# A change to a kernel

A Trainium2 kernel in Tile. Each change is traced through the code before it is run; then its result is given, and at the end why.

## The inputs

From the reference program:

~~~python
D_MODEL = 1024
BATCH = 1
SEQ = 1024
DEPTH = 1
CHUNK = 64
N_LEFT_CHUNKS = 8
HEAD_DIM = 64
N_HEADS_A = 8
N_HEADS_B = 8
WIDTH_A = N_HEADS_A * HEAD_DIM
WIDTH_B = N_HEADS_B * HEAD_DIM
MIX_WIDTH = WIDTH_A + WIDTH_B
MAX_REL = 128
Q_BLOCK = 128
D_FF = 2816
CONV_WIDTH = 3
EPS = 1e-6
NEG_INF = -1e30
kernel_name = "hybrid_chunked_stickbreaking_convffn"
_drawn_inputs = setup_inputs
def setup_inputs(seed: int = 0) -> dict:
    key = jax.random.key(seed)
    ks = jax.random.split(key, 16)
    f32 = jnp.float32
    x = jax.random.normal(ks[0], (BATCH, SEQ, D_MODEL), f32)
    norm1_g = 1.0 + 0.02 * jax.random.normal(ks[1], (DEPTH, D_MODEL), f32)
    w_in = jax.random.normal(ks[2], (DEPTH, D_MODEL, 3 * MIX_WIDTH), f32) * D_MODEL ** -0.5
    rel_bias = 0.1 * jax.random.normal(ks[3], (DEPTH, N_HEADS_A, 2 * MAX_REL + 1), f32)
    norm_a_g = 1.0 + 0.02 * jax.random.normal(ks[4], (DEPTH, WIDTH_A), f32)
    norm_b_g = 1.0 + 0.02 * jax.random.normal(ks[5], (DEPTH, WIDTH_B), f32)
    w_out = jax.random.normal(ks[6], (DEPTH, MIX_WIDTH, D_MODEL), f32) * MIX_WIDTH ** -0.5
    norm2_g = 1.0 + 0.02 * jax.random.normal(ks[7], (DEPTH, D_MODEL), f32)
    w_ffn_in = jax.random.normal(ks[8], (DEPTH, D_MODEL, 2 * D_FF), f32) * D_MODEL ** -0.5
    conv_w = jax.random.normal(ks[9], (DEPTH, CONV_WIDTH, 2 * D_FF), f32) * CONV_WIDTH ** -0.5
    conv_b = 0.01 * jax.random.normal(ks[10], (DEPTH, 2 * D_FF), f32)
    w_ffn_out = jax.random.normal(ks[11], (DEPTH, D_FF, D_MODEL), f32) * D_FF ** -0.5
    final_g = 1.0 + 0.02 * jax.random.normal(ks[12], (D_MODEL,), f32)
    return {"x": x, "norm1_g": norm1_g, "w_in": w_in, "rel_bias": rel_bias,
            "norm_a_g": norm_a_g, "norm_b_g": norm_b_g, "w_out": w_out,
            "norm2_g": norm2_g, "w_ffn_in": w_ffn_in, "conv_w": conv_w,
            "conv_b": conv_b, "w_ffn_out": w_ffn_out, "final_g": final_g}
def setup_inputs(seed=0):
    import zlib
    import numpy as np
    out = dict(_drawn_inputs(seed))
    spreads = {}
    factors = {'norm_a_g': 5.319, 'norm_b_g': 5.129, 'norm2_g': 5.023, 'conv_b': 8.0, 'final_g': 2.887}
    for name, (base, spread) in spreads.items():
        noise = np.random.default_rng([zlib.crc32(name.encode()), seed]).standard_normal(out[name].shape)
        drawn = base * np.exp(spread * noise) if base else spread * noise
        out[name] = __import__('jax').numpy.asarray(drawn.astype(out[name].dtype))
    for name, factor in factors.items():
        out[name] = (out[name] * factor).astype(out[name].dtype)
    return out
~~~

## The kernel

This version passes the check below. Parts that the changes do not touch are left out, as marked.

~~~python
from collections import deque
from contextlib import ExitStack, contextmanager
import concourse.bass as bass
import concourse.tile as tile
from concourse import mybir
from concourse._compat import with_exitstack
from concourse.masks import make_identity, make_lower_triangular
F32 = mybir.dt.float32
F32R = mybir.dt.float32r
BF16 = mybir.dt.bfloat16
AF = mybir.ActivationFunctionType
ALU = mybir.AluOpType
AX = mybir.AxisListType
P = 128
T = 1024
D = 1024
KT = 8
G = 2
GW = 512
# ... lines 20 to 24 left out
RING = 7
POOL_I = (0, 3, 6)
T_SLOTS = {
    "t2": ("s0", "s1", "s2", "s3"), "t3": ("s11", "s6", "h1", "l1"), "t4": ("h2", "l2", "x4", "x5"),
}
# ... lines 30 to 36 stand in the diff
BEHIND_V = {"V": 1.0, "S": 5.0, "D": 7.0}
RATE_B, LEAD_B = 10.0, 4.0
RATES_A, LEAD_A = (11.0, 13.0, 13.0, 13.0), 6.5
LAG = 0.25
START = 8.0
SLACK = 0.6
# ... lines 43 to 46 left out
ROW_STEP = 7
PATIENCE = 12
WARM = 10
TAIL_A = (6, 8, 4)
# ... lines 51 to 57 stand in the diff
@with_exitstack
def tile_hybrid_block(
    ctx: ExitStack,
    tc: tile.TileContext,
    xT: bass.AP,
    x_rows: bass.AP,
    consts: bass.AP,
# ... lines 65 to 70 left out
    outT: bass.AP,
):
    nc = tc.nc
    V, S, PE, GP = nc.vector, nc.scalar, nc.tensor, nc.gpsimd
    cp = ctx.enter_context(tc.tile_pool(name="cp", bufs=1))
    wp = ctx.enter_context(tc.tile_pool(name="wp", bufs=2))
    ps = ctx.enter_context(tc.tile_pool(name="ps", bufs=2, space=bass.MemoryType.PSUM))
    dp = ctx.enter_context(tc.tile_pool(name="dp", bufs=1, space=bass.MemoryType.DRAM))
    pools = {}
    @contextmanager
    def stage(name):
        with tc.tile_pool(
            name=f"{name}p", bufs=2, space=bass.MemoryType.PSUM, reuse_waits="tile"
        ) as pools["psum"]:
            with tc.tile_pool(name=f"{name}s", bufs=2, reuse_waits="tile") as pools["sbuf"]:
                yield
    def big(name):
        return pools["psum"].tile([P, 2 * GW], F32, tag="big", name=name)
    def zbank(name):
        return pools["psum"].tile([P, GW], F32, tag="z", name=name, bufs=4)
    def med(name):
        return ps.tile([P, GW], F32, tag="med", name=name)
    def pj(name):
# ... lines 94 to 103 stand in the diff
    GP.memset(ones, 1.0)
    eps = one("eps", "eps", shape=(P, 1))
    GP.memset(eps, EPS)
    def sub(out, a, b, eng=None):
        (eng or V).tensor_tensor(out=out, in0=a, in1=r32(b), op=ALU.subtract)
# ... lines 109 to 113 left out
            raw = wp.tile([P, D], F32, tag="wr", name=f"{name}_r", bufs=1)
# ... lines 115 to 120 left out
    def rows(g):
        return slice(g * GW, (g + 1) * GW)
    def mm3(outs, wh, wl, sl, mh, ml, first, last, groups=(0, 1)):
        for i, (w, t) in enumerate(((wh, mh), (wh, ml), (wl, mh))):
            for o, g in zip(outs, groups):
                PE.matmul(
                    o, w[:, sl], t[:, rows(g)],
                    start=first and i == 0, stop=last and i == 2,
                )
    def cols(k):
        return slice(k * P, (k + 1) * P)
    def root(r, sums, width):
        S.activation(r, sums, AF.Sqrt, bias=eps, scale=1.0 / width)
        V.reciprocal(r, r)
    def totals(sums, nc_, name):
        o = med(f"{name}_ms")
        for n, s in enumerate(sums):
            for c in range(nc_):
                PE.matmul(
                    o[:, 2 * c : 2 * c + 2], s[:, cols(c)], ones,
                    start=n == 0 and c == 0, stop=n == len(sums) - 1, skip_group_check=True,
                )
        return o[:, : 2 * nc_].rearrange("p (c u) -> p c u", u=2)[:, :, 0]
    def rstd(sums, c0, c1, width, rn, name):
        root(rn[:, c0:c1], totals(sums, c1 - c0, name), width)
    def across(ob, rn, c0, c1):
        for c in range(c0, c1):
            PE.transpose(ob[:, cols(c - c0)], rn[:, c : c + 1].to_broadcast([P, P]), ident)
    def spread(rn, c0, c1, rb, name):
        ob = med(f"{name}_rb")[:, : (c1 - c0) * P]
        across(ob, rn, c0, c1)
        S.copy(rb, ob)
# ... lines 153 to 157 left out
    rn3 = one("rn3", "rn3", shape=(P, 8))
    with tc.tile_pool(name="kp", bufs=2) as kp:
        def work(tag, name, dt=F32):
            return pools["sbuf"].tile([P, 2 * GW], dt, tag=tag, name=name)
        def half_work(tag, name, dt=F32, bufs=4):
            return pools["sbuf"].tile([P, GW], dt, tag=tag, name=name, bufs=bufs)
        def slot(k, name, dt=F32):
            return one(f"x{k}", name, dt, pool=cp if k < 8 else kp) if k < 8 else kp.tile(
# ... lines 166 to 196 left out
        def all_v():
# ... lines 198 to 202 left out
            def own(tag, dt=F32R, shape=(P, T)):
                return pools["sbuf"].tile(list(shape), dt, tag=tag, name=f"v_{tag}", bufs=1)
# ... lines 205 to 216 left out
            t2_low = area(wp.tile([P, D], F32R, tag="wr", name="t2l", bufs=1)) + [
                kp.tile([P, GW], F32R, tag="eb", name=f"t2l{i}") for i in range(2)
            ]
            t4_low = []
            row = area(kp.tile([P, D], F32, tag="rb", name="row", bufs=1))
# ... lines 222 to 460 left out
        class Flow:
            def __init__(self):
                self.now, self.free, self.chains = 0.0, dict.fromkeys("VSGDL", 0.0), []
            def add(self, *ops, after=(), behind=None, slack=0.0):
                c = Chain(ops, self.now + LAG + slack, after, behind, slack)
                self.chains.append(c)
                return c
            def start(self, c):
                if c.behind and not c.behind.begun or not all(a.done for a in c.after):
                    return None
                ready = max([c.t] + [a.t for a in c.after])
# ... lines 472 to 496 left out
            def emit(self, *chains):
                for c in chains:
                    while not c.done:
                        if not self.step():
                            raise RuntimeError("a chain waits for what never comes")
            def need(self, *chains):
                self.emit(*chains)
                self.now = max([self.now] + [c.t for c in chains])
# ... lines 505 to 507 left out
        def on_v(n, do, own="V"):
            return own, n / 960 + 0.075, 0.09, do
        def on_s(n, do):
            return "S", n / 1200 + 0.1, 0.1, do
# ... lines 512 to 515 left out
        class Ring:
            def __init__(self, n):
                self.users, self.last = deque([None] * n), None
            def chain(self, *ops, after=(), then=(), slack=SLACK):
# ... lines 520 to 593 left out
                        t = pools["sbuf"].tile([P, T], F32R, tag=tag, name=f"{what}_{self.n}", bufs=1)
# ... lines 595 to 597 left out
                        l = pools["sbuf"].tile([P, GW], F32R, tag="c", name=f"{what}l_{self.n}", bufs=1)
# ... lines 599 to 607 left out
        flow, raw_chains = Flow(), {}
# ... lines 609 to 661 left out
        A, B = slice(0, 64), slice(64, 128)
# ... lines 663 to 701 left out
        def project_qk(n):
            for what in ("q", "k") if n > 4 else ("k",):
# ... lines 704 to 709 left out
                for i, (g, k) in enumerate(steps):
# ... lines 711 to 722 left out
                    last = count[g] == KT
# ... lines 724 to 750 left out
        HS = (A, B)
        class BlockB:
# ... lines 753 to 792 left out
                    self.at[h] = pools["sbuf"].tile(
                        [P, T + P], F32, tag="pt", name=f"t{self.nm}_{h}"
                    )
# ... lines 796 to 805 left out
            def output(self, yy):
# ... lines 807 to 809 left out
                for j in range(nk):
                    for h in range(2):
                        off = (i + j) * P + h * 64
# ... lines 813 to 830 left out
        class BlockA:
            def __init__(self, p, i):
                self.p, self.i, self.n = p, i, p + 4
                self.nk = min(KT - i, 5)
                self.cost = self.nk / 30
                self.pr, self.chain, self.turned = [None] * 2, [None] * 2, []
            def scores(self, h):
# ... lines 838 to 840 left out
                bias, qs, nm = bias_of[p][0], cols(i), f"a{p}_{i}_{h}"
                s, mine = bigs.get(f"s{nm}")
# ... lines 843 to 847 left out
                elif nk == 1:
# ... lines 849 to 854 left out
                for o, k0, kw in regions:
                    PE.matmul(o, q[:, qs], k[:, k0 : k0 + kw], start=True, stop=False)
                    PE.matmul(o, q[:, qs], l[:, k0 : k0 + kw], start=False, stop=True)
                    flow.work(kw / 1200 + 0.03)
                bb = bias[:, h, :] if nk > 1 else bias[:, h, :P]
                if not h:
                    self.st = kp.tile([P, 6], F32, tag="st", name=f"st{nm}", bufs=4)
                st = self.st
                pr = pools["sbuf"].tile([P, 5 * P], F32, tag="ws", name=f"p{nm}", bufs=3)
# ... lines 864 to 871 left out
                def top():
                    V.tensor_reduce(
                        out=st[:, h : h + 1], in_=full, axis=AX.XY if nk == 5 else AX.X, op=ALU.max,
# ... lines 875 to 877 left out
                self.chain[h] = flow.add(
                    on_v(2 * P + 100 * (nk == 5), mask),
                    on_v(w, top),
                    on_s(w + 170, lambda: S.activation(
                        po, full, AF.Exp, bias=st[:, h : h + 1], accum_out=st[:, 2 + h : 3 + h]
                    )),
# ... lines 884 to 891 stand in the diff
                nk, nm = self.nk, f"a{self.p}_{self.i}"
                m = min(nk, 4)
                ready(self.chain[h])
                odd = self.i % 2
                if not h and not odd:
                    pts[self.p] = pools["sbuf"].tile([P, 2, 10, P], F32, tag="pt", name=f"pt{nm}", bufs=1)
                pt = self.pt = pts[self.p]
                turns = [(f"{h}", pt[:, h, 3 * odd : 3 * odd + 2 * m - 1 : 2, :], [(h, b) for b in range(m)])]
                if h and nk == 5:
                    turns.append(("2", pt[:, :, 1 if odd else 8, :], [(b, 4) for b in range(2)]))
                for name, o, parts in turns:
                    tp, mine = meds.get(f"tp{nm}_{name}")
                    for b, (src, c) in enumerate(parts):
                        PE.transpose(tp[:, cols(b)], self.pr[src][:, cols(c)], ident)
                    flow.work(0.109 * len(parts))
                    w = len(parts)
                    tp = tp[:, : w * P].rearrange("p (b c) -> p b c", c=P)
                    mine.append(flow.add(on_s(w * P, lambda o=o, tp=tp: S.copy(o, tp))))
# ... lines 910 to 920 stand in the diff
                ready(*self.turned, *mate.turned)
                parts = [(i + u, pt[:, :, 2 * u : 2 * u + 2, :], slice(0, 2 * P)) for u in range(1, min(mate.nk, 4) + 1)]
                parts.append((i, pt[:, :, 0, :], slice(0, P)))
                if mate.nk == 5:
                    parts.append((i + 5, pt[:, :, 1, :], slice(P, 2 * P)))
                for j, (c, t, q) in enumerate(parts):
                    for h in range(2):
                        PE.matmul(
                            yy[HS[h], q], v[:, c * P + h * 64 : c * P + (h + 1) * 64], t[:, h],
                            start=j == 0, stop=j == len(parts) - 1, skip_group_check=True,
# ... lines 931 to 937 stand in the diff
            for c in range(4):
                PE.matmul(
                    o[:, 2 * c : 2 * c + 2], sums[:, cols(c)], ones,
                    start=c == 0, stop=True, skip_group_check=True,
                )
            flow.work(0.9)
            o = o[:, :8].rearrange("p (c u) -> p c u", u=2)[:, :, 0]
            if extra:
                op = on_v(4, lambda: V.tensor_tensor(out=out, in0=out, in1=o, op=ALU.add))
            else:
                op = on_v(4, lambda: V.tensor_copy(out, o))
            mine.append(flow.add(op, after=extra))
            return mine[0]
        def flow_root(r, after):
            return flow.add(
                on_s(1300, lambda: S.activation(r, r, AF.Sqrt, bias=eps, scale=1.0 / 512)),
                on_v(8, lambda: V.reciprocal(r, r)),
                after=after,
            )
        def flow_spread(rn, g, rb, name):
            ob, mine = meds.get(f"{name}_rb")
            across(ob, rn, 4 * g, 4 * g + 4)
            flow.work(0.44)
            mine.append(flow.add(on_s(GW, lambda: S.copy(rb, ob))))
            return mine[0]
        def prepare_b(g):
            r = rows(g)
            for i in range(4, 8):
                if g == 0:
                    yh[i], yl[i] = hpair(i, "y")
                def begin(i=i):
                    for t, x in zip(spill[i - 4], (yh[i], yl[i])):
                        nc.sync.dma_start(r32(x[:, r]), t[:, r])
                yb_chains[i, g] = flow.add(load(512, begin), after=[spilled[i - 4]])
        def out_part(wh, wl, base, d, g, name):
            o, mine = pjs.get(f"{name}_{d}_{g}")
            for k in range(base, base + 4):
# ... lines 975 to 979 left out
                if c:
                    flow.need(c)
                off = (k - base) * 256 + (d % 2) * P
                mm3([o], wh, wl, slice(off, off + P), yh[k], yl[k], k == base, k == base + 3, (g,))
# ... lines 984 to 986 left out
            x = x2[d][:, rows(g)]
            rb, rb_chains = rb_of[base]
# ... lines 989 to 1012 left out
        rb1 = kp.tile([P, T], F32, tag="rb", name="rb1", bufs=1)
        at = {"qk": -1, "av": -1}
        zs, bs = Banks(zbank, flow.need, 4), Banks(med, flow.need)
        eb_last = [None, None]
        def product(o, own, left, what, start=True):
# ... lines 1018 to 1028 left out
        def out_in_place(n, what, t, r, after):
            x = {}
            def scale():
# ... lines 1032 to 1046 left out
        def copy_chain(do, after=()):
# ... lines 1048 to 1050 left out
        def early(n):
            own = ahead[n]
# ... lines 1053 to 1115 left out
        def first_query():
            own = ahead[0]
# ... lines 1118 to 1123 left out
            for g in range(G):
                o, mine = zs.get(f"q4_{g}")
                for k in range(KT):
                    mm3([o], lead["h"], lead["l"], cols(k), hh[k], hl[k], k == 0, k == KT - 1, (g,))
                    flow.work(0.68)
                    if (g, k) == (0, 3):
                        for i in range(2):
                            ob, his = zs.get(f"rb1_ob{i}")
# ... lines 1132 to 1163 left out
        def ready(*chains):
            for c in chains:
                while not c.done or c.t > flow.now + 0.3:
                    us = next(fill, None)
                    if us is None:
                        break
                    done[0] += us
            flow.need(*chains)
        def need(n):
            advance()
            while n not in qk_chains:
                c = next(fill)
                if c is not None:
                    done[0] += c
                advance()
            if n not in v_of:
                raise RuntimeError("v was not asked for")
# ... lines 1181 to 1187 left out
        def finish_b(n, y):
            gain, parts = c1(C_GY + 4 + n), []
# ... lines 1190 to 1211 left out
        with stage("b"):
            b_acts = [pools["sbuf"].tile([P, T], F32, tag=f"b{i}", name=f"acts{i}", bufs=1) for i in range(3)]
            first = pools["sbuf"].tile([P, T], BF16, tag="first", name="first", bufs=1)
# ... lines 1215 to 1222 left out
            for b in range(len(items) + 3):
                cur, h = items[b] if b < len(items) else (None, 0)
                step = (RATE_B / 16 if cur else DRAIN) / (1.5 if b < 2 else 3)
                if cur:
                    n = cur.n
                    if n not in yb_of:
                        need(n)
                        ready(*qk_chains[n])
                        yb_of[n] = kp.tile([P, T], F32, tag=f"y{(0, 1, 2, 1)[n]}", name=f"y{n}", bufs=1)
                        at["qk"] = n - 1
                    cur.scores(h)
# ... lines 1234 to 1238 left out
                if ending:
                    pair, ending = ending, []
                    n = pair[0].n
                    if pair[0].i == ORDER_B[0]:
                        ready(*v_chains[n])
                    yy, mine = meds.get(f"y{pair[0].nm}")
                    i0, i1 = sorted(o.i for o in pair)
                    for o in pair:
                        o.output(yy[:, cols(o.i == i1)])
                    def copy(y=yb_of[n], yy=yy, i0=i0, i1=i1):
                        S.copy(
                            y.rearrange("p (c t) -> p c t", t=P)[:, i0 : i1 + 1 : i1 - i0, :],
                            yy[:, : 2 * P].rearrange("p (c t) -> p c t", t=P),
                        )
                    mine.append(flow.add(on_s(2 * P, copy)))
                    y_chains.setdefault(n, []).append(mine[0])
                    if pair[-1].i == ORDER_B[-1]:
# ... lines 1256 to 1258 left out
                        finish_b(n, yb_of[n])
# ... lines 1260 to 1267 left out
        a_stage = stage("a")
        a_stage.__enter__()
        blocks = [BlockA(p, i) for p in range(4) for i in range(KT)]
# ... lines 1271 to 1279 stand in the diff
            def copy():
                if i % 4 == 1:
                    yq_of[p] = kp.tile([P, GW], F32, tag="sq", name=f"yq{p}_{i}", bufs=1)
                V.tensor_tensor(
                    out=yq_of[p][:, (i % 4 - 1) * P : (i % 4 + 1) * P], in0=yy[:, : 2 * P],
                    in1=x["t"][:, : 2 * P], op=ALU.mult,
                )
# ... lines 1287 to 1290 left out
            c = fs.chain(on_s(2 * P, spread), on_v(2 * P, copy), then=yq_chains, slack=0.0)[1]
            mine.append(c)
            yq_chains[0] = c
            if i % 4 == 1:
                return
            if i == 3:
                yh[p] = kp.tile([P, T], F32R, tag=f"y{p}", name=f"yh{p}", bufs=1)
                if p < 2:
                    yl[p] = work("wq", f"yl{p}", F32R)
                else:
                    yl[p] = kp.tile([P, T], F32R, tag="v", name=f"yl{p}", bufs=4)
                if p == 0:
                    sq_of[0] = kp.tile([P, T], F32, tag="y3", name="sq_a", bufs=1)
            gain, yhr, ylr, sq = c1(C_GY + p), yh[p][:, r], yl[p][:, r], sq_of[0][:, r]
            def low():
                V.scalar_tensor_tensor(
                    out=ylr, in0=yq_of[p], scalar=gain, in1=r32(yhr), op0=ALU.mult, op1=ALU.subtract
                )
            ops = [
                on_s(GW, lambda: S.activation(yhr, yq_of[p], AF.Copy, scale=gain)),
# ... lines 1311 to 1317 stand in the diff
        for b in range(len(blocks) + 2):
            cur = blocks[b] if b < len(blocks) else None
            turning = blocks[b - 1] if 0 <= b - 1 < len(blocks) else None
            ending = blocks[b - 2] if 0 <= b - 2 < len(blocks) else None
            step = (cur.cost * RATES_A[cur.p] if cur else DRAIN) / 4
            if b == len(blocks):
                at["qk"] = 7
            if cur and cur.i == 0:
                n, p = cur.n, cur.p
                at["qk"] = n - 1
                need(n)
                ready(*qk_chains[n])
            advance()
            if cur and cur.i == 4 and cur.p < 3:
                need(cur.n + 1)
            if b in (2, 3):
                g = b - 2
                rn_chains["b", g] = flow_totals(yb_of[0][:, rows(g)], f"nb_{g}", rn2[:, 4 * g : 4 * g + 4])
                if g == 1:
                    rn_chains["b"] = flow_root(rn2, [rn_chains["b", g] for g in range(G)])
            if cur and cur.p == 0 and cur.i in (3, 6):
                load_v(cur.i // 3 + 5)
            if cur and cur.i == 2:
                if cur.p < 3:
                    load_bias(cur.p + 1)
                if cur.p == 1:
                    flow.need(rn_chains["b"])
                    rbb = kp.tile([P, T], F32, tag="v", name="rbb", bufs=4)
# ... lines 1346 to 1355 stand in the diff
                if ending and h == 0 and ending.i % 2:
                    if ending.i == 1:
                        ready(*v_chains[ending.n])
# ... lines 1359 to 1361 left out
                    for j in range(2):
                        blocks[b - 3 + j].spread(yy[:, cols(2 + j)])
# ... lines 1364 to 1371 left out
        for _ in range(TAIL_A[0]):
# ... lines 1373 to 1376 left out
        for _ in w_missed:
# ... lines 1378 to 1381 left out
        done_a = flow_root(rn3, [rn_chains["a", g] for g in range(G)])
        rba = kp.tile([P, T], F32, tag="rb", name="rba", bufs=1)
        for _ in range(TAIL_A[1]):
            next(fill, None)
        flow.need(done_a)
        rba_chains = []
        rb_of[0] = rba, rba_chains
        for g in range(G):
            for _ in range(TAIL_A[2]):
                next(fill, None)
            rba_chains.append(flow_spread(rn3, g, rba[:, rows(g)], f"na_{g}"))
        for _ in fill:
# ... lines 1394 to 1397 left out
        def norm_part(d, r, accs, pool, name):
            x2_part(x2, d, r, accs, pool, name)
        def x2_part(x2, d, r, accs, pool, name, sq=None):
            own = KT - len(accs)
            if d == 0 or d > own:
                S.activation(accs[max(d - own, 0)], x2[d][:, r], AF.Square)
            else:
                if sq is None:
                    sq = pool.tile([P, GW], F32, tag="sq", name=f"{name}_sq{d}", bufs=1)
                sq = sq[:, : r.stop - r.start]
                S.activation(sq, x2[d][:, r], AF.Square)
# ... lines 1409 to 1415 stand in the diff
            rstd(accs[g], 4 * g, 4 * g + 4, D, rn1, f"n2_{g}")
            yield
            ob = med(f"n2_{g}_rb")
            across(ob, rn1, 4 * g, 4 * g + 4)
            low = []
            for i, k in enumerate(K_ORDER[g]):
                if g == 0:
                    hp2[k] = hpair(k, "h2", H2_TAGS.get(k))
                f, (h, l) = x2[k][:, r], (t[:, r] for t in hp2[k])
                V.scalar_tensor_tensor(
                    out=f, in0=f, scalar=c1(C_G2 + k), in1=ob, op0=ALU.mult, op1=ALU.mult
# ... lines 1427 to 1431 left out
                if i == KT - 1:
# ... lines 1433 to 1438 left out
            S.copy(up_w[ct][0], up_r[ct])
        def first_low(ct):
            sub(up_w[ct][1], up_r[ct], up_w[ct][0])
# ... lines 1442 to 1448 stand in the diff
                    for ct in (0, NF):
                        nc.sync.dma_start(up_r[ct], w_up[ct])
                if g == 0 and d % 2 == 0:
# ... lines 1452 to 1459 left out
                if first is not None:
                    first_high(first)
                nc.sync.dma_start(x2_d[d][:, rows(g)], x2[d][:, rows(g)])
# ... lines 1463 to 1473 stand in the diff
        def minus(out, a, b, eng):
            eng.tensor_tensor(out=out, in0=a, in1=b, op=ALU.subtract)
        def plus(out, a, b, eng):
            eng.tensor_tensor(out=out, in0=a, in1=b, op=ALU.add)
        def piece(src, name, eng=None):
            h, l = [fp.tile([P, GW], F32R, tag=t, name=f"{name}{t}", bufs=RING) for t in ("ph", "pl")]
# ... lines 1480 to 1489 left out
        class Left:
# ... lines 1491 to 1505 left out
            def make(self, what, eng=None):
# ... lines 1507 to 1509 left out
                elif what == "s2":
                    minus(g[:, lo], v[:, lo], g[:, lo], eng or V)
                elif what == "s4":
# ... lines 1513 to 1515 left out
            def high(self, what):
                h, l = [
                    fp.tile([P, GW], F32R, tag=t, name=f"u{what}_{self.f}{t}", bufs=RING)
# ... lines 1519 to 1537 left out
        def combine_all(what):
            low = None
            for k in range(4 if what == "t4" else 0):
                minus(x2[k + 4][:, lo], x2[k + 4][:, lo], x2[k + 4][:, hi], V)
# ... lines 1542 to 1557 left out
        def product(o, f, left, what, start=True):
            wh, wl = up_p[f].pop(left)
            for k in range(4):
                bh, bl = right(what, k)
                for i, (w, t) in enumerate(((wh, bh), (wh, bl), (wl, bh))):
                    PE.matmul(
                        o, w[:, cols(k)], t, start=start and k == 0 and i == 0,
                        stop=k == 3 and i == 2, skip_group_check=True,
                    )
        class Finish:
# ... lines 1568 to 1571 left out
            def first(self, w):
# ... lines 1573 to 1575 left out
                S.activation(t, self.c[w], AF.Identity, bias=c1(C_CB + ct), scale=c1(C_W2 + ct))
            def taps(self, w):
                ct, o, t = self.ct(w), self.c[w], self.t[w]
                for lag, c in ((1, C_W1), (2, C_W0)):
                    V.scalar_tensor_tensor(
                        out=t[:, : T - lag], in0=o[:, lag:], scalar=c1(c + ct),
                        in1=t[:, : T - lag], op0=ALU.mult, op1=ALU.add,
# ... lines 1583 to 1585 left out
            def gate(self):
                V.tensor_tensor(out=self.t["v"], in0=self.t["v"], in1=self.t["g"], op=ALU.mult)
                nc.sync.dma_start(act_d[self.f], self.t["v"])
        def up_first():
            o = {(g, ct): zbank(f"u{ct}_{g}") for g in range(G) for ct in (0, NF)}
            c = {f: (at("s7", f"cg{f}"), at("s8", f"cv{f}")) for f in (0,)}
            raws = [at(t, f"up1_r{i}") for i, t in enumerate(("s9", "s10"))]
            for t, ct in zip(raws, (1, NF + 1)):
                nc.sync.dma_start(t, w_up[ct])
            load_up(2)
            w1 = [[], []]
            def weights1(n):
                w1[n] += [piece(raws[n][:, r], f"up1_{n}{i}") for i, r in enumerate(halves)]
            def plain(o, w, k, g, first, last, r=None):
                wh, wl = w
                for i, (a, t) in enumerate(((wh, 0), (wh, 1), (wl, 0))):
                    PE.matmul(
                        o, a[:, cols(k if r is None else r)], hp2[k][t][:, rows(g)],
                        start=first and i == 0, stop=last and i == 2,
                    )
# ... lines 1606 to 1612 stand in the diff
                        next(norms[1])
                    plain(o[0, ct], up_w[ct], k, 0, k == 0, k == KT - 1)
                    n += 1
                S.copy(c[0][ct // NF][:, lo], o[0, ct])
# ... lines 1617 to 1622 left out
            for i, k in enumerate(K_ORDER[1]):
                for ct in (0, NF):
                    plain(o[1, ct], up_w[ct], k, 1, i == 0, i == KT - 1)
# ... lines 1626 to 1641 left out
            def product_1(n, bank):
                os = [bank(f"u1_{n}{g}") for g in range(G)]
                for k in range(KT):
                    for g in range(G):
                        plain(os[g], w1[n][k // 4], k, g, k == 0, k == KT - 1, k % 4)
                return lambda: [S.copy(c[1][n][:, rows(g)], os[g]) for g in range(G)]
# ... lines 1648 to 1800 left out
        def prepare_down(entry):
# ... lines 1802 to 1804 left out
            a, b, nm = None, None, f"{p}_{i}"
# ... lines 1806 to 1853 left out
        ready = iter([(i, p) for _, i, p in entries])
        steps = {}
        def step_down():
            e = next(ready, None)
# ... lines 1858 to 1868 left out
        waiting = []
        def freed(i, p):
# ... lines 1871 to 1877 left out
            elif i == 5 and p in (5, 6):
# ... lines 1879 to 1890 left out
        def last_down(chunk, x2):
            accs = [
                at(where[1 + i // 2, 2 + i % 2], f"n3_acc{i}") for i in range(4)
            ]
            res = [
                at(where[7, i], f"res{i}").rearrange("p (d t) -> p d t", d=4) for i in range(2)
            ]
            sqs = [at(where[8, i], f"n3_sq{i}") for i in range(2)]
            def final(c0, c_end):
# ... lines 1900 to 1925 stand in the diff
                        todo.pop(0)
            todo = []
            for c0, c_end in LAST:
                sl = slice(c0 * P, c_end * P)
                for d in range(KT):
                    o = (med if d % 2 else pj)(f"dnl_{d}_{c0}")[:, : (c_end - c0) * P]
                    for n, f in enumerate(chunk):
                        (wh, wl), (xh, xl) = last_w[f], last_x[f]
                        for i, (w, t) in enumerate(((wh, xh), (wh, xl), (wl, xh))):
                            PE.matmul(
# ... lines 1936 to 1945 stand in the diff
                    elif d in (2, 3, 4):
                        go(1)
                todo.append(final(c0, c_end))
# ... lines 1949 to 1959 stand in the diff
                load_up(f + 2)
            left = Left(f + 1) if f + 1 < NF else None
            if left:
                def after(n):
                    pass
            else:
                for n, slot in enumerate(("wr", "h0", "s4", "s5")):
                    load_down(0, n, slot)
                def after(n):
# ... lines 1969 to 1976 left out
                    if n == 3:
                        for p, slot in zip(range(1, 5), ("x6", "x7", "x0", "x1")):
                            load_down(p, 2, slot)
                        for p, slot in zip(range(1, 5), ("x2", "x3", "h3", "l3")):
# ... lines 1981 to 1985 left out
        for d, slot in enumerate(("h4", "l4", "h5", "l5", "h6", "l6", "h7", "l7")):
# ... lines 1987 to 1989 left out
        for n, (c, i, p) in enumerate(entries):
            ps_ = CHUNKS[c]
            if p == ps_[0]:
                if i == 2:
                    bank[c, i] = bank[c, 0]
                elif i in (3, 6):
# ... lines 1996 to 2008 left out
            for m in range(4):
                for j, (w, t) in enumerate(((wh, xh), (wh, xl), (wl, xh))):
                    PE.matmul(
                        o[m], w[:, cols(m)], t,
                        start=i in (0, 1, 4, 5) and p == ps_[0] and j == 0,
                        stop=p == ps_[-1] and j == 2, skip_group_check=True,
# ... lines 2015 to 2030 left out
        with tc.manual_schedule(engines={V.engine, GP.engine}):
            last_down([2 * NP, 2 * NP + 1], x2n)
    pe_order.__exit__(None, None, None)
def _layout(inputs):
    import numpy as np
    def a(name):
        return np.asarray(inputs[name])
    def cols(v):
        return v.reshape(-1, P).T
    def tiles(w):
        k, n = w.shape
        return w.reshape(k // P, P, n // P, P).transpose(2, 1, 0, 3).reshape(n // P, P, k)
    w_in = a("w_in")[0]
    w_v = np.concatenate([w_in[:, 2560:3072], w_in[:, 1024:1536]], axis=1)
    w_out = a("w_out")[0].reshape(2, 4, P, 4, 2 * P)[::-1].transpose(0, 3, 2, 1, 4).reshape(8, P, D)
    w_v = w_v.reshape(8, P, D)
    rel = a("rel_bias")[0]
    idx = np.clip(np.arange(2 * P)[None, :] - np.arange(P)[:, None], -P, P) + P
    conv_w = a("conv_w")[0]
# ... lines 2050 to 2057 stand in the diff
    )
    return {
        "xT": a("x")[0, ::-1].T.reshape(KT, P, T),
        "x_rows": a("x")[0, ::-1].reshape(KT, P, D),
        "consts": consts,
        "toep": rel[:, idx].transpose(1, 0, 2),
# ... lines 2064 to 2069 left out
def kernel(**inputs):
# ... lines 2071 to 2075 left out
    for name, v in _layout(inputs).items():
        v = _np.ascontiguousarray(v)
        arrays[f"in_{name}_dram"] = v
        args.append(
            nc.dram_tensor(f"in_{name}_dram", v.shape, mybir.dt.from_np(v.dtype), kind="ExternalInput").ap()
        )
    out = nc.dram_tensor("out_0_dram", (KT, P, T), F32, kind="ExternalOutput").ap()
# ... lines 2083 to 2086 left out
~~~

## The check

Each version is built for the chip and then run in the instruction-level simulator with its race detector on. The run must end, and the outputs must be finite and agree with the reference within bounds. A version can fail by a data race, a semaphore race, a deadlock, NaN or inf, wrong values, a read of memory that it has not written, or a refusal by the build. The simulator fills memory that was never written with NaN and refuses most reads of bytes that still belong to an earlier tile. Tile gives a tile its slot at its first write; tiles of one tag take their slots in the order in which the code first writes them, while other ready work may be reordered; a deadlock over slots is found when the kernel is built. The race detector takes semaphore waits and drains, with what follows from them, as order. Queue order serves between TensorE's matmuls and transposes, except in the row-tile case below; on another engine it does not order a compute instruction's write after an earlier compute instruction's read, whatever the distance. It also counts as data races, when nothing orders them, two engines on one PSUM bank and 32-partition quadrant, reads included; two matmuls from different row tiles of one tiling mode into one bank and quadrant; and two Pool instructions in which different Q7 cores both read or both write the same 16 partitions, the cores being counted from each operand's start partition. A wait on an engine's compute instruction covers its earlier compute instructions. Most reads of SBUF or PSUM bytes last written under another tensor's name are refused, padding included.

## Change 1, to the kernel above

~~~diff
--- before.py
+++ after.py
@@ -30,7 +30,8 @@
 CHUNKS = (range(5), range(5, 10))
 LAST = ((0, 3), (3, 6), (6, 8))
 ORDER_B = (7, 0, 6, 1, 5, 2, 4, 3)
-POOL_D = {3: (2,), 6: (6, 7), 8: (2, 4)}
+POOL_D = {3: (2,), 6: (6, 7)}
+ENDS = ((0, 0), (4, 0), (2, 1), (6, 0))
 BACK, BACK_STEP = 1.0, 0.6
 BEHIND_V = {"V": 1.0, "S": 5.0, "D": 7.0}
 BACK, BACK_STEP = 1.0, 0.6
@@ -51,7 +52,7 @@
 X2_TAGS = ("h1", "l1", "h2", "l2", "x4", "x5", "h0", "l0")
 LATE_W = ("wo6", "wo7")
 H2_TAGS = {0: ("x6", "x7"), 1: ("x0", "x1"), 2: ("x2", "x3")}
-C_G1, C_G2, C_GY, C_GF, C_W0, C_W1, C_W2, C_CB, C_TB = 0, 8, 16, 24, 32, 76, 120, 164, 208
+C_G1, C_G2, C_GY, C_GF, C_TB, C_W0, C_W1, C_W2, C_CB = 0, 8, 16, 24, 32, 40, 84, 128, 172
 C_N = 216
 def r32(ap):
     return ap.bitcast(F32)
@@ -94,10 +95,12 @@
         return ps.tile([P, GW], F32, tag="pj", name=name)
     def one(tag, name, dt=F32, shape=(P, T), pool=cp):
         return pool.tile(list(shape), dt, tag=tag, name=name)
-    cst = one("cst", "cst", shape=(P, C_N))
-    nc.scalar.dma_start(cst, consts[:, :C_N])
+    cst = one("cst", "cst", shape=(P, C_W0))
+    nc.scalar.dma_start(cst, consts[:, :C_W0])
+    conv = {}
     def c1(off):
-        return cst[:, off : off + 1]
+        t, off = (cst, off) if off < C_W0 else (conv["t"], off - C_W0)
+        return t[:, off : off + 1]
     ident = one("ident", "ident", shape=(P, P))
     make_identity(nc, ident)
     ones = one("ones", "ones", shape=(P, 2))
@@ -884,8 +887,15 @@
                     after=[bias_of[p][1]],
                 )
                 if h:
+                    odd = i % 2
+                    if not odd:
+                        shares[p] = pools["sbuf"].tile([P, 2, 2, 64], F32, tag="sh", name=f"sh{nm}", bufs=1)
+                    self.share = shares[p][:, odd]
+                    def widen(o=self.share):
+                        S.copy(o, st[:, 4:6].rearrange("p (h c) -> p h c", c=1).to_broadcast([P, 2, 64]))
                     self.scale = flow.add(
-                        on_v(8, lambda: V.reciprocal(st[:, 4:6], st[:, 2:4])), after=self.chain
+                        on_v(8, lambda: V.reciprocal(st[:, 4:6], st[:, 2:4])), on_s(P, widen),
+                        after=self.chain,
                     )
                 mine.append(self.chain[h])
             def turn(self, h):
@@ -910,11 +920,7 @@
                     self.turned += mine
             def spread(self, rr):
                 flow.need(self.scale)
-                for h in range(2):
-                    PE.matmul(
-                        rr[HS[h], :], self.st[:, 4 + h : 5 + h].to_broadcast([P, 64]), ident,
-                        start=True, stop=True, skip_group_check=True,
-                    )
+                PE.transpose(rr, self.share.rearrange("p h c -> p (h c)"), ident)
                 flow.work(0.11)
             def output(self, yy, mate):
                 i, v, pt = self.i, v_of[self.n], self.pt
@@ -931,7 +937,7 @@
                         )
                     flow.work(0.109 * (q.stop - q.start) / P)
                 flow.work(0.15)
-        pts, x2, yh, yl, yb_of, yq_of, bias_of = {}, {}, {}, {}, {}, {}, {}
+        shares, pts, x2, yh, yl, yb_of, yq_of, bias_of = {}, {}, {}, {}, {}, {}, {}, {}
         rb_of, sq_of, y_chains, x2_chains, yb_chains = {}, {}, {}, {}, {}
         def flow_totals(sums, name, out, extra=()):
             o, mine = meds.get(f"{name}_ms")
@@ -1271,9 +1277,10 @@
         run(LEAD_A)
         last_sum, rn_chains, yq_chains = {}, {}, [None]
         def add_last(g):
-            flow.need(yq_chains[0])
+            own = yq_of[3] if g else sq_of[0][:, rows(0)]
+            flow.need(last_sum[3, g])
             rn_chains["a", g] = flow_totals(
-                yq_of[3], f"na{g}", rn3[:, 4 * g : 4 * g + 4], [rn_chains["a", g]]
+                own, f"na{g}", rn3[:, 4 * g : 4 * g + 4], [rn_chains["a", 1]] if g else ()
             )
         def collect(p, i, yy, mine):
             r, ops = rows(i // 4), []
@@ -1311,7 +1318,7 @@
                 on_v(GW, low, "VL"),
                 on_s(GW, lambda: S.activation(yq_of[p] if p else sq, yq_of[p], AF.Square)),
             ]
-            if 0 < p < 3:
+            if 0 < p < 3 or p and not r.start:
                 ops.append(on_g(GW, lambda: GP.tensor_tensor(out=sq, in0=sq, in1=yq_of[p], op=ALU.add)))
             yq_chains[0] = flow.add(*ops, after=[c])
             last_sum[p, i // 4] = yq_chains[0]
@@ -1346,10 +1353,9 @@
                     rb_of[4] = rbb, [
                         flow_spread(rn2, g, rbb[:, rows(g)], f"nb_{g}") for g in range(G)
                     ]
-            if cur and cur.p == 3 and cur.i in (3, 4):
-                g = cur.i - 3
-                ready(last_sum[2, g])
-                rn_chains["a", g] = flow_totals(sq_of[0][:, rows(g)], f"na_{g}", rn3[:, 4 * g : 4 * g + 4])
+            if cur and cur.p == 3 and cur.i == 4:
+                ready(last_sum[2, 1])
+                rn_chains["a", 1] = flow_totals(sq_of[0][:, rows(1)], "na_1", rn3[:, 4:8])
             for h in range(2):
                 if cur:
                     cur.scores(h)
@@ -1409,7 +1415,7 @@
                 GP.tensor_tensor(out=accs[0], in0=accs[0], in1=sq, op=ALU.add)
         wa = []
         acc0 = kp.tile([P, 2 * GW], F32, tag="v", name="n2_acc0", bufs=4)
-        accs = {0: [acc0[:, rows(i)] for i in range(2)]}
+        accs = {0: [acc0[:, rows(0)]]}
         hp2 = [None] * KT
         def second_norm(g):
             r = rows(g)
@@ -1442,7 +1448,7 @@
         for g in range(G):
             if g == 1:
                 at1 = wp.tile([P, 2 * GW], F32, tag="wr", name="n2_at1", bufs=1)
-                accs[1] = [at1[:, rows(i)] for i in range(2)]
+                accs[1] = [at1[:, rows(0)]]
             for d in range(KT):
                 if (g, d) == (0, 5):
                     up_r = {ct: kp.tile([P, D], F32, tag="v", name=f"up{ct}_r", bufs=4) for ct in (0, NF)}
@@ -1463,11 +1469,13 @@
                 norm_part(d, rows(g), accs[g], kp, f"n2_{g}")
                 if first is not None:
                     first_low(first)
-                for _ in range((0, (1, 1, 1, 1, 1, 1, 1, 2)[d])[g]):
+                for _ in range((0, (0, 1, 1, 1, 1, 1, 2, 2)[d])[g]):
                     next(norms[0])
         a_stage.__exit__(None, None, None)
     with stage("ffn"):
         fp = pools["sbuf"]
+        conv["t"] = fp.tile([P, C_N - C_W0], F32, tag="conv", name="conv", bufs=1)
+        nc.sync.dma_start(conv["t"], consts[:, C_W0:C_N])
         def at(slot, name, dt=F32):
             pool = wp if slot == "wr" else fp if slot[0] == "s" else cp
             return pool.tile([P, T], dt, tag=slot, name=name, bufs=1)
@@ -1606,7 +1614,7 @@
             n = 0
             for ct in (0, NF):
                 for k in range(KT):
-                    if n == 5:
+                    if n == 6:
                         next(norms[1])
                         weights1(0)
                     if n >= 10:
@@ -1900,26 +1908,37 @@
                 sl = slice(c0 * P, c_end * P)
                 last = accs[: {3: 1, 6: 2, 8: 4}[c_end]]
                 rstd([a[:, sl] for a in last], c0, c_end, D, rn2, f"n3_{c0}")
+                if c_end == KT:
+                    for d in range(4, KT):
+                        gain(d)
                 yield
                 n = (c_end - c0) * P
                 ob = zbank(f"n3_{c0}_rb")[:, :n]
                 across(ob, rn2, c0, c_end)
                 rb = fp.tile([P, GW], F32, tag="eb", name=f"n3_{c0}_rbs", bufs=1)[:, :n]
                 S.copy(rb, ob)
+                if c_end == KT:
+                    for a, g in ENDS:
+                        y = res[a // 4][:, a % 4 : a % 4 + 2, :]
+                        f = (rb if g else ob).rearrange("p (o t) -> p o t", o=1).to_broadcast([P, 2, n])
+                        (GP if g else V).tensor_tensor(out=y, in0=y, in1=f, op=ALU.mult)
+                        nc.sync.dma_start(outT[a : a + 2, :, sl].rearrange("d p t -> p d t"), y)
+                    return
                 pool_d = POOL_D[c_end]
                 for d in range(KT) if c_end == 6 else sorted(range(KT), key=lambda d: d not in pool_d):
-                    x = x2[d][:, sl]
-                    y = res[d // 4][:, d % 4, :] if c_end == KT else x
+                    x = y = x2[d][:, sl]
                     if d in pool_d:
                         GP.tensor_tensor(out=y, in0=x, in1=rb, op=ALU.mult)
                     else:
                         V.scalar_tensor_tensor(
                             out=y, in0=x, scalar=c1(C_GF + d), in1=ob, op0=ALU.mult, op1=ALU.mult
                         )
-                    if c_end < KT:
-                        nc.sync.dma_start(outT[d][:, sl], y)
+                    nc.sync.dma_start(outT[d][:, sl], y)
                     if d not in pool_d:
                         yield
+            def gain(d):
+                y = res[d // 4][:, d % 4, :]
+                S.activation(y, y, AF.Copy, scale=c1(C_GF + d))
             def go(steps):
                 for _ in range(steps):
                     while todo and next(todo[0], 1):
@@ -1936,10 +1955,14 @@
                                 o, w[:, cols(d)], t[:, sl], start=n == 0 and i == 0,
                                 stop=n == len(chunk) - 1 and i == 2,
                             )
-                    V.tensor_tensor(out=x2[d][:, sl], in0=x2[d][:, sl], in1=o, op=ALU.add)
+                    y = x2[d][:, sl] if c_end < KT else res[d // 4][:, d % 4, :]
+                    V.tensor_tensor(out=y, in0=x2[d][:, sl], in1=o, op=ALU.add)
                     last = accs[: {3: 1, 6: 2, 8: 4}[c_end]]
-                    x2_part(x2, d, sl, [a[:, sl] for a in last], None, f"n3_{c0}", sqs[d % 2][:, :GW])
-                    if d in POOL_D[c_end]:
+                    x2_part({d: y}, d, slice(0, y.shape[1]), [a[:, sl] for a in last], None, f"n3_{c0}", sqs[d % 2][:, :GW])
+                    if c_end == KT:
+                        if d < 4:
+                            gain(d)
+                    elif d in POOL_D[c_end]:
                         S.activation(x2[d][:, sl], x2[d][:, sl], AF.Copy, scale=c1(C_GF + d))
                     if c_end < KT:
                         go((d > 1) + 2 * (d == KT - 1))
@@ -1949,11 +1972,6 @@
             go(3)
             next(todo[-1])
             go(20)
-            for i in range(4):
-                nc.sync.dma_start(
-                    outT[2 * i : 2 * i + 2, :, sl].rearrange("d p t -> p d t"),
-                    res[i // 2][:, 2 * (i % 2) : 2 * (i % 2) + 2, :],
-                )
         done = up_second(up_first())
         for f in range(3, NF):
             if f + 2 < NF:
@@ -2050,8 +2068,8 @@
     consts = np.concatenate(
         [
             cols(a("norm1_g")[0]), cols(a("norm2_g")[0]), cols(a("norm_a_g")[0]),
-            cols(a("norm_b_g")[0]), cols(a("final_g")), cols(conv_w[0]), cols(conv_w[1]),
-            cols(conv_w[2]), cols(a("conv_b")[0]), np.broadcast_to(rel[:, -1], (P, 8)),
+            cols(a("norm_b_g")[0]), cols(a("final_g")), np.broadcast_to(rel[:, -1], (P, 8)),
+            cols(conv_w[0]), cols(conv_w[1]), cols(conv_w[2]), cols(a("conv_b")[0]),
             np.zeros((P, GW), np.float32),
         ],
         axis=1,
~~~

### Trace

**Step 1. Inventory.**
- `POOL_D` loses key 8; `ENDS` is new.
- Constant columns are reordered, `C_TB` to 32 and the conv block to 40..215. `cst` shrinks to 40 columns. `conv["t"]` is filled in stage ffn.
- `BlockA.scores` gains tag "sh", bufs=1, [P,2,2,64], and an S copy `widen`.
- `spread` becomes one PE transpose into `rr`.
- `add_last`, the GP condition in `collect`, and the totals at p=3 change.
- `accs` for the second norm have one member each; the `next(norms)` counts move.
- `last_down` writes `res` directly, applies gain on S, multiplies in pairs and sends DMAs per pair.
- `_layout` moves the `rel` columns.

**Step 2. Constants.** Widths are 8, 8, 4+4, 8, 8 and then four of 5632/128 = 44. The starts are 0, 8, 16, 24, 32, 40, 84, 128 and 172, ending at 216 = `C_N`. They match the new tuple, and the zeros still begin at 216. `c1` sends offsets below 40 to `cst`, others to `conv["t"]` minus 40; the last is 215-40 = 175 of 176 columns. Are conv offsets used before the DMA? The printed uses are in `Finish.first` and `taps`, both inside stage ffn after the load, and Tile tracks that DMA write. Any hidden direct slice of `cst` cannot be judged.

**Step 3. The share write.** `S.copy(o, st[:, 4:6]...to_broadcast([P, 2, 64]))` reads two columns with step 0 and writes [P,2,64] in SBUF, which ScalarE may do. It follows the V reciprocal in one chain. `st` is a local of the call and `o` is bound by default, so a late emission takes the right tile. `shares` is among eight names given eight dicts.

**Step 4. Slot life of "sh".** With b=0, block 0 takes tile X half 0; at b=1 block 1 takes half 1. At b=2, `scores(1)` of block 2 calls for tile Y. Spreads of blocks 0 and 1 come at b=3 (`ending.i` = 1), so Y's widen may be traced before X's last readers. Does that deadlock? Y's first write waits for the transposes of X. Those need widens 0 and 1, already emitted by `flow.need(self.scale)`, a `med` bank, and earlier PE work. None depends on widen 2: its result serves only block 2's spread at b=5. The S engine is under no printed manual order (`pe_order` appears to be PE's, and the last block names V and GP), so other S work may pass the waiting widen if the left-out lines set none. A middle trip, b=13, has blocks 10 and 11 read while block 12 waits, the same shape. At b=33, `cur` is None and blocks 30 and 31 are read with no successor. No cycle results.

**Step 5. The transpose.** `share.rearrange("p h c -> p (h c)")` is [P,128] fp32, `ident` is fp32, and `rr` = `yy[:, cols(2 + j)]` is [128,128] fp32 in PSUM. The output row h*64+c, column t, is 1/sum of head h at t, exactly what the two old matmuls gave. An fp32 transpose sets and clears bits like a matmul; the old pair also started over all four quadrants of that bank. The Trainium skill (PSUM) says a start clears bits, not data, so finished output sums in columns 0..255 survive. The lines between output and spread are partly left out, but either order works as whole calls.

**Step 6. Norm sums, side a.** For g=0, p=0 writes `sq`, p=1,2 add, and now p=3 with `not r.start` adds too. `add_last(0)` needs `last_sum[3, 0]`, takes `sq_of[0][:, rows(0)]` with `extra=()`, so `flow_totals` copies rather than adds. For g=1, p=3 stays in `yq_of[3]` after the in-place Square, and totals of p=0..2 are set at i=4, then added. Each is counted once. Can the lambda see a newer `yq_of[3]`? The copy of i=5 carries `then=yq_chains`, holding the chain that ends with the GP add, so it follows. `last_sum[2, 1]` is set at b=25, before b=28. The calls of `add_last` are left out.

**Step 7. Second norm.** With one acc, `own` = 7: d=0 writes `accs[0]`, d=1..7 go through `sq` and the GP add, and no index 1 arises. `totals` loops over one member, and the unused half is never read. The step list sums 0+1*5+2+2 = 9, as 1*7+2 did. In `up_first` the single step moves from n=5 to 6, still before 10.

**Step 8. Generator counts.** `final(6,8)` now has a single yield, and `next(todo[-1])` has no default, so could it raise? `final(0,3)` yields 1+7 = 8. During (3,6), go gives 5 for d=2..6 and 3 at d=7: eight. During (6,8), the first go exhausts it and takes yield 1 of `final(3,6)`; the next two take 2 and 3. `go(3)` takes 4, 5, 6 of 1+6 = 7. `next(todo[-1])` therefore reaches the first yield of the last one. `go(20)` takes yield 7, then exhausts both. No StopIteration escapes, and `POOL_D[8]` is never looked up.

**Step 9. The last columns.** `res[d // 4][:, d % 4, :]` is [P,256], equal to `sl` = 768..1023. `x2_part({d: y}, d, slice(0, 256), ...)` reads `x2[d][:, r]` = y, with accs of 256 columns; `own` = 4, so d=5,6,7 write accs 1..3. Gain comes after the Square, at once for d<4 and in the first step for 4..7, so squares use ungained values. Each pair is gained once. `ENDS` covers 0-1, 4-5, 2-3, 6-7. V takes `ob` as its one PSUM input; GP takes `rb` from SBUF. S reading `ob` beside V is one bank within a tensor, which Tile serializes. The S read-then-write of y is likewise an access-history dependency.

**Step 10. Earlier first write of `res`.** It now happens at d=0 of (6,8), with V's order fixed. If slots `where[7, i]` held `last_w` or `last_x`, matmuls of d=1..7 would still read them and V would stall for ever. The assignment is left out. The printed `elif i == 5 and p in (5, 6)` hints at reuse of other pairs, so the question stays open but weak.

**Step 11. Space.** Stage a gains 1024 B for "sh" and loses 704 B in `cst`; ffn is level. The total cannot be formed.

**Step 12. Weighing.** No printed line gives a fault. The riskiest access is the "sh" slot reuse, closed by `flow.need(self.scale)` with PE work independent of the waiting widen. The residue is the hidden `where[7, i]` slots and space. The forecast is a pass.

Verdict before the run: it passes the check (chance of passing: 79 in 100).

### Result

The version deadlocked.

~~~text
DeadlockException: Deadlock detected!
Tile wo4_r_5338 (needed by I-5339, InstDMACopy from kernel.py::629) is waiting for a slot of tag 'wr' of pool 'wp' (bufs=1); all of that tag's slots are held by wo6_r_5048.
Tile yh3_5139 (needed by I-5164, InstActivation from kernel.py::1317) is waiting for a slot of tag 'y3' of pool 'kp' (bufs=1); all of that tag's slots are held by sq_a_3768.
Tile sa3_6_1_5184 (needed by I-5185, InstMatmult from kernel.py::859) is waiting for a slot of tag 'big' of pool 'ap' (bufs=2); all of that tag's slots are held by sa3_5_1_5148, sa3_6_0_5172.
If the tiles on a line above must be live at the same time, raise bufs= for their tag or give some of them another tag.
  line 2101, in kernel: with tile.TileContext(nc, schedule_with_timeline_sim=True) as tc:
~~~

## Trying a fix

The message's second line is the root: yh3's first write, the Copy activation I-5164, waits for slot "y3", held by sq_a. The new condition `p and not r.start` makes block pair 3 add its squares into `sq_of[0]`, in a chain whose first op is that activation; `add_last(0)` reads the sum later still. So sq_a cannot be released before yh3 is written, nor yh3 written before the release. The original read sq_a's last totals at `cur.i` 3 and 4, before `collect` for i=3. The stalls of sa3_6_1 and wo4_r likely follow. A repair needs separate slots for yh3 and sq_a. Tag "rb" is likely free once pair 3's projections end, and `rba` can follow sq_a in "y3"; swapping them needs no space.

~~~diff
--- before.py
+++ after.py
@@ -1302,5 +1302,5 @@
                 return
             if i == 3:
-                yh[p] = kp.tile([P, T], F32R, tag=f"y{p}", name=f"yh{p}", bufs=1)
+                yh[p] = kp.tile([P, T], F32R, tag=f"y{p}" if p < 3 else "rb", name=f"yh{p}", bufs=1)
                 if p < 2:
                     yl[p] = work("wq", f"yl{p}", F32R)
@@ -1387,5 +1387,5 @@
         S.preload_act_table_set("sqrt_and_others")
         done_a = flow_root(rn3, [rn_chains["a", g] for g in range(G)])
-        rba = kp.tile([P, T], F32, tag="rb", name="rba", bufs=1)
+        rba = kp.tile([P, T], F32, tag="y3", name="rba", bufs=1)
         for _ in range(TAIL_A[1]):
             next(fill, None)
~~~

yh3 now waits for rb1, whose readers should all be emitted by the `need` and `ready` calls for n=7 before `collect` reaches i=3. `rba` waits only for sq_a's totals, on which `done_a` already depends. Both tags hold 4096 bytes per partition, so space is unchanged. The risk is a left-out late reader of rb1, or a later fault in `last_down` that this deadlock hid; a pass is still more likely. Chance of passing: 79 in 100.

The patched version passed the check.

The run confirms the swap: with `yh3` in tag "rb" and `rba` in "y3" the build finishes and the check passes, though the patched version was not run on a chip. That `rb1`'s readers are all emitted before `yh3` is written was a guess at left-out lines; the run shows only that none of them has to wait for `yh3`. The fault is cured and change 1 stays whole; `yh3` now waits for `rb1`'s last readers instead. Separate slots are not the only repair, though the try says that a repair needs them: restoring the p=3 sums should also mend it, at the cost of that part.

## Why change 1 failed

The rule comes from the statement of Tile under the check and from the message: a tile gets its slot at its first write, and a bufs=1 slot frees only after the last access of its holder.

Before the change, the totals at `cur.i in (3, 4)` were the last printed reads of `sq_a`. Those precede `collect(3, 3)`; its call is left out, but `ending = blocks[b - 2]` puts it where `cur.i` is 5.

On a chip. The build stops while the instructions are being ordered, so no program exists and nothing reaches a chip.

The trace in hindsight. Step 6 stopped short, though what it says of the sums holds. It recorded that "p=3 with `not r.start` adds too" and "takes `sq_of[0][:, rows(0)]`", then checked the count of the squares and the order of the chains. It never asked who else uses the tag of `sq_a`. Substituting p=3 into the printed `tag=f"y{p}"` gives "y3", with bufs=1. The order of `ops`, Copy before Square before Pool add, then settles it, because the Square overwrites `yq_of[3]` in place and cannot move ahead of the Copy that reads it.

Step 4 examined slot life only for the new tag "sh", although the change also lengthened the life of an old tile. Step 12's "No printed line gives a fault" is therefore false, and so is its naming of the "sh" reuse as the riskiest access. Its residue of hidden `where[7, i]` slots and space leaves out the "y3" slot that failed.

Step 10's open question about `res` is not this failure: the patched version keeps the early write of `res` and passes. The recounted numbers in steps 2, 7, 8 and 9 hold.

To carry over. When a change adds a later read or write of an existing tile, substitute the loop indices into the computed tags of its pool and list the tiles that share its tag. Then check that the new last access does not wait, through its chain, a queue or another slot, for the first write of a tile that needs this slot. A first write that merely stands earlier in the code does no harm if that access does not wait for it, as with the "sh" tiles of step 4.
